# A change to a kernel

A Trainium2 kernel in raw Bass. Each change is traced through the code before it is run; then its result is given, and at the end why.

## The inputs

From the reference program:

~~~python
D_MODEL = 1024
BATCH = 1
SEQ = 1024
DEPTH = 2
N_A = max(1, DEPTH // 2)
N_B = DEPTH - N_A
D_CONV = D_MODEL
CONV_K = 3
N_HEADS = 16
HEAD_DIM = D_MODEL // N_HEADS
D_ATTN = N_HEADS * HEAD_DIM
Q_BLOCK = 128
EPS = 1e-6
DEPTH_2 = 1
CHUNK = 64
POOL_WINDOWS = (2, 4, 8, 16)
N_POOL_GROUPS = len(POOL_WINDOWS)
POOL_GROUP_DIM = D_MODEL // 8
POOL_DIM = N_POOL_GROUPS * POOL_GROUP_DIM
N_HEADS_2 = 8
HEAD_DIM_2 = D_MODEL // 16
V_HEAD_DIM = 2 * HEAD_DIM_2
QK_DIM = N_HEADS_2 * 2 * HEAD_DIM_2
V_DIM = N_HEADS_2 * V_HEAD_DIM
IN_DIM = POOL_DIM + 2 * QK_DIM + V_DIM
D_FF = 4 * D_MODEL
N_BRANCHES = 2
_drawn_inputs = setup_inputs
def setup_inputs(seed=0):
    out = dict(first_inputs(seed))
    for name, value in second_inputs(seed + 1).items():
        if name != "x":
            out[name + "_2"] = value
    return out
def setup_inputs(seed=0):
    import zlib
    import numpy as np
    out = dict(_drawn_inputs(seed))
    spreads = {}
    factors = {'a_mod_b': 3.24,
     'a_norm_g': 3.092,
     'kv_mod_b': 8.0,
     'kv_norm_g': 8.0,
     'b_mod_b': 7.354,
     'b_norm_g': 8.0,
     'g_k_2': 3.519,
     'g_sub_2': 2.973,
     'b_gate_2': 8.0,
     'pool_scale_2': 3.918}
    for name, (base, spread) in spreads.items():
        noise = np.random.default_rng([zlib.crc32(name.encode()), seed]).standard_normal(out[name].shape)
        drawn = base * np.exp(spread * noise) if base else spread * noise
        out[name] = __import__('jax').numpy.asarray(drawn.astype(out[name].dtype))
    for name, factor in factors.items():
        out[name] = (out[name] * factor).astype(out[name].dtype)
    return out
~~~

## The kernel

This version passes the check below. Parts that the changes do not touch are left out, as marked.

~~~python
from contextlib import ExitStack
import numpy as np
import concourse.bass as bass
from concourse import mybir
F32 = mybir.dt.float32
F32R = mybir.dt.float32r
ALU = mybir.AluOpType
ACT = mybir.ActivationFunctionType
AX_X = mybir.AxisListType.X
ds = bass.ds
P = 128
D = 1024
S = 1024
KT = D // P
ST = S // P
HALF = 512
# ... lines 17 to 19 left out
HD = 64
# ... lines 21 to 23 left out
C_KV = C_AOUT + KT
C_QZ = C_KV + 2 * KT
C_BOUT = C_QZ + 2 * KT
# ... lines 27 to 33 left out
C_FF = C_WO + KT
# ... lines 35 to 46 left out
K_ID, K_TRI, K_BD, K_DIST, K_LAM = 0, 128, 256, 384, 384 + S
NC_ = K_LAM + 4 * HD
# ... lines 49 to 55 stand in the diff
_at = (1, 1, 1)
for _name, *_k in _USES:
# ... lines 58 to 65 left out
        self.eng, self.sem, self.n = eng, sem, 0
# ... lines 67 to 81 left out
def blocks_of(t, g):
    return range(4 * g, min(t + 1, 4 * g + 4))
GROUPS = np.cumsum([len(range(0, t + 1, 4)) for t in range(ST)]).tolist()
# ... lines 85 to 91 stand in the diff
    with ExitStack() as ctx:
        def sem(name):
# ... lines 94 to 100 stand in the diff
            return t
        X_AT = at[0]
        X = place("X", KT * S)
        HH = place("HH", KT * S, F32R)
        HL = place("HL", KT * S, F32R)
        WR0 = place("WR0", D)
# ... lines 107 to 119 stand in the diff
        NLAM = place("NLAM", 1)
        GQ8 = place("GQ8", 1)
        GS8 = place("GS8", 1)
        ATT0 = at[0]
        TMP = [place(f"TMP{i}", S + (0 if i in (2, 3) else PADW)) for i in range(5)]
        T = [t[:, 0:S] for t in TMP]
# ... lines 126 to 137 stand in the diff
        YPL = place("YPL", 4 * S, F32R, r)
        MXH = place("MXH", 4 * S, F32R, r)
        MXL = place("MXL", 4 * S, F32R, r)
# ... lines 141 to 158 stand in the diff
        dQR, dKR, dVR = ([nc.alloc_sbuf_tensor_at(f"d{n}{i}", [P, S], F32, offset=a[i]) for i in range(2)]
                         for n, a in zip(("QR", "KR", "VR"), raw_at))
        dSQ, dRS, dP1 = (place("d" + n, S, F32, r) for n in ("SQ", "RS", "P1"))
# ... lines 162 to 166 left out
        PS = ctx.enter_context(nc.psum_tensor("PS", [P, 8 * HALF], F32))
        PAIR = [PS[:, p * S:(p + 1) * S] for p in range(4)]
        OSUM = (S + HALF, 2 * S + HALF)
        TB = 3 * S
# ... lines 171 to 182 stand in the diff
            return t[:, i * S:(i + 1) * S] if isinstance(i, int) else t[:, ds(i * S, S)]
        def col(t, i):
# ... lines 185 to 194 left out
        w_hi = sem("w_hi")
        w_lo = sem("w_lo")
        chunk_done = sem("chunk_done")
        free = [sem(f"free{p}") for p in range(3)]
# ... lines 199 to 219 left out
        kv_vh = sem("kv_vh")
        st_k = sem("st_k")
        st_v = sem("st_v")
        b_ld = sem("b_ld")
        b_sg = sem("b_sg")
# ... lines 225 to 231 stand in the diff
        b_atl = sem("b_atl")
        b_av = sem("b_av")
        b_o = sem("b_o")
        b_st = sem("b_st")
# ... lines 236 to 275 left out
        def _(sp):
# ... lines 277 to 306 left out
            sp.wait_ge(sq_added, 2 * KT)
            with sp.Fori(0, KT) as i:
# ... lines 309 to 322 stand in the diff
                    if k >= 4:
# ... lines 324 to 330 stand in the diff
            load_w(C_QZ + 3)
            def attention_b(j, par, first=False):
                load_w(2 * j + (C_QZ + 4))
                if not first:
                    sp.wait_ge(b_o, ST * j)
                    sp.dma_start(row(y_b, j - 1), bZS[1 - par][:, :]).then_inc(b_st, 16)
                load_kv(j + 1, 1 - par)
                load_w(2 * j + (C_QZ + 5))
            attention_b(0, 0, first=True)
            with sp.Fori(0, (KT - 2) // 2) as i:
                for m in range(2):
                    attention_b(2 * i + (1 + m), 1 - m)
            sp.wait_ge(b_o, ST * (KT - 1))
            sp.wait_ge(b_st, 16 * (KT - 2))
            operand_back(y_b, "y")
            sp.wait_ge(b_o, ST * KT)
            for k in range(KT):
                sp.dma_start(kt(X, k), x_b[k]).then_inc(ld_xr, 16)
            with sp.Fori(0, KT) as c:
                load_w(c + (C_BOUT + 2))
            with sp.Fori(0, 4) as c:
                load_w(c + (C_POOL + 2))
            with sp.Fori(0, KT // 2) as i:
                for m in range(2):
# ... lines 355 to 357 left out
                    sp.dma_start(row(g_a, 2 * i + m), T[2]).then_inc(ga_st, 16)
# ... lines 359 to 411 left out
        def _(pe):
# ... lines 413 to 418 left out
            def step(c, slot, pair, RH, RL, k, nk=KT):
                if k == 0:
                    pe.wait_ge(w_hi, c + 1)
                    pe.wait_ge(w_lo, c + 1)
                b = slice(k * P, (k + 1) * P)
                last = mm3(pair * S, WH[slot][:, b], WL[slot][:, b], RH, RL, k, k == 0, k == nk - 1)
                if k == nk - 1:
                    last.then_inc(chunk_done, 1)
# ... lines 427 to 457 left out
            for k in range(KT):
                pe.wait_ge(sq, k + 1)
                for h in (HALF, 0) if k == KT - 1 else (0, HALF):
                    last = pe.matmul(PS[:, 2 * S + h:2 * S + h + HALF], ONES[:, :], T[2 + k % 2][:, h:h + HALF],
# ... lines 462 to 478 left out
            def kv_chunks(i, first=False):
                def turn_values():
                    pe.wait_ge(free[0], i + (u[0] + 1))
                    pe.wait_ge(free[2], i + u[2])
                    for t in range(ST):
                        b = slice(t * P, (t + 1) * P)
                        last = pe.transpose(PS[:, 2 * S + t * P:2 * S + (t + 1) * P], VST[:, b], IDF[:, :])
# ... lines 486 to 488 left out
                else:
                    chunk(2 * i + C_KV, 0, 0, i + u[0])
                    pe.wait_ge(free[1], i + u[1])
                    for k in range(KT):
                        if k == 2:
                            turn_values()
                        step(2 * i + (C_KV + 1), 1, 1, HH, HL, k)
# ... lines 496 to 508 stand in the diff
                if t == 1:
                    parts = [parts[i] for i in (0, 3, 4, 5, 1, 2)]
                for i, (kb, v, a) in enumerate(parts):
                    r = 1 if kb == t else 0
                    last = pe.matmul(PS[:, OB + (2 * n + r) * P:OB + (2 * n + 2) * P], v[:, kb * P:(kb + 1) * P],
                                     a[:, (2 * kb + r) * P:(2 * kb + 2) * P], start=(i == 0), stop=(i == len(parts) - 1))
                return last
            def next_chunk(c, slot, name, k):
                if k == 0:
                    pe.wait_ge(free[0], USED["bout" if name == "y" else name][0])
                pe.wait_ge(f_lo, FILL[name] + k + 1)
                step(c, slot, 0, HH, HL, k)
# ... lines 521 to 577 stand in the diff
                    attention_b(2 * i + (1 + m), 1 - m)
            attention_b(KT - 1, 1, fill=False)
# ... lines 580 to 594 left out
            for g in range(4):
# ... lines 596 to 601 left out
                last = mm3((g % 2) * S, WH[cg % 2][:, b], WL[cg % 2][:, b], MXH, MXL, g, True, True)
# ... lines 603 to 632 left out
                def turn(s, g):
                    if s < 0 and first or g >= len(GROUP_BLOCKS[s % ST]):
                        return
                    pe.wait_ge(d_a, ST * j + (s + 1))
                    if not (first and s == 0 and g == 0):
                        pe.wait_ge(d_atl, NG * j + (group_index(s) + g))
                    for n, kb in enumerate(blocks_of(s % ST, g)):
                        last = pe.transpose(PS[:, TB + n * P:TB + (n + 1) * P], dP0[s % 2][:, kb * P:(kb + 1) * P], IDF[:, :])
                    last.then_inc(d_t, 1)
# ... lines 642 to 672 left out
                def steps(n):
                    nonlocal k
                    for _ in range(n if fill else 0):
                        c = k // KT
                        if k % KT == 0:
                            pe.wait_ge(free[0], used + (1 + c))
                        step(3 * j + (C_QKV2 + 3 + c), (C_QKV2 + 3 * par + 3 + c) % 2, 0, HH, HL, k % KT)
                        k += 1
# ... lines 681 to 735 left out
        def _(act):
# ... lines 737 to 752 left out
            def operand_hi(name, k, own):
                if k < KT - 2:
                    times = (1 + (k % 4 < 2)) * (name == "ab") + k // 4 + 1
                    act.wait_ge(back[k % 4], 16 * times)
                src = STG[name][k % 4] if k < KT - 2 else own[k % 2]
                act.activation(kt(HH, k), src[:, :], ACT.Identity).then_inc(f_hi, 1)
            def split_w1():
                act.wait_ge(ld_w, 32)
                act.activation(WH[1][:, :], WR0[:, :], ACT.Identity).then_inc(w_hi, 1)
            act.wait_ge(ld_cb, 16)
            act.activation(TP, CB, ACT.Sigmoid).then_inc(s_sig, 1)
# ... lines 764 to 769 stand in the diff
                    act.wait_ge(sq_added, k - 1)
# ... lines 771 to 776 left out
            with act.Fori(0, KT) as j:
                act.wait_ge(chunk_done, 4 * j + 2)
# ... lines 779 to 804 left out
            with act.Fori(0, KT) as i:
                act.wait_ge(chunk_done, 2 * i + (C_KV + 2))
# ... lines 807 to 814 stand in the diff
                split_w(2 * i + (C_KV + 3), 1)
            fill_hi("qz", 5 * KT)
            act.wait_ge(f_lo, FILL["qz"] + KT)
            act.wait_ge(chunk_done, C_QZ + 2)
            act.activation(bQH[0][:, :], PAIR[0], ACT.Identity).then_inc(b_qh, 1)
            split_w(C_QZ + 2, 0)
# ... lines 821 to 863 stand in the diff
            with act.Fori(0, (KT - 2) // 2) as i:
                for m in range(2):
                    attention_b(2 * i + (1 + m), 1 - m)
# ... lines 867 to 956 left out
                def turned(s, g):
                    if s < 0 and first or g >= len(GROUP_BLOCKS[s % ST]):
                        return
                    bl = blocks_of(s % ST, g)
                    act.wait_ge(d_t, NG * j + (group_index(s) + g + 1))
                    if g == 0 and s % 2 == 0 and not (first and s < 4):
                        act.wait_ge(d_av, ST // 2 * j + s // 2 - 1)
                    act.activation(at_blocks(ATH[s // 2 % 2], s % 2, bl[0], bl[-1] + 1), turned_blocks(len(bl)),
                                   ACT.Identity).then_inc(d_ath, 1)
# ... lines 966 to 1054 left out
        def _(dve):
# ... lines 1056 to 1060 left out
            def low(dst, value, high):
                return dve.tensor_tensor(dst, value, high.bitcast(F32), ALU.subtract)
# ... lines 1063 to 1087 left out
            def operand_lo(name, k, own):
                dve.wait_ge(f_hi, FILL[name] + k + 1)
                src = STG[name][k % 4] if k < KT - 2 else own[k % 2]
                low(kt(HL, k), src[:, :], kt(HH, k)).then_inc(f_lo, 1)
# ... lines 1092 to 1094 left out
                if done:
                    ins.then_inc(mod_ready, 1)
# ... lines 1097 to 1103 stand in the diff
            dve.wait_ge(s_sig, 1)
            dve.tensor_tensor(CB, CB, TP, ALU.mult).then_inc(s_sc, 1)
            dve.wait_ge(s_sc, 1)
            def modulation(dst, weights):
                dve.tensor_tensor_reduce(out=weights, in0=weights, in1=CB, scale=1.0, scalar=0.0, op0=ALU.mult, op1=ALU.add,
                                         accum_out=dst).then_inc(mod_done, 1)
# ... lines 1110 to 1156 left out
            def new_residual(name, base, gate, added):
                links(dve.memset(T[1], 0.0))
                with dve.Fori(0, KT // 2) as i:
                    for m in range(2):
# ... lines 1161 to 1163 left out
                        if gate is None:
                            dve.tensor_tensor(x, PAIR[s], x, ALU.add).then_inc(free[s], 1)
                        else:
                            mul_add(x, PAIR[s], col(MOD, 2 * i + (gate + m)), x).then_inc(free[s], 1)
                        add_square(2 * i + (added + m), T[1], T[2 + m])
            new_residual("aout", C_AOUT, 2 * KT, KT)
            dve.wait_ge(mod_ready, 1)
# ... lines 1171 to 1177 stand in the diff
            dve.wait_ge(f_lo, FILL["qz"] + KT)
            for c in bC:
                links(dve.memset(c[:, S:S + 1], 1.0))
            def queries_lo(j, par):
                dve.wait_ge(b_qh, j + 1)
                low(bQL[par][:, :], PAIR[0], bQH[par][:, :]).then_inc(free[0], 1)
            def gate(j, par):
                pair = 1 if isinstance(j, int) and j == 0 else 0
                dve.wait_ge(b_sg, j + 1)
                dve.tensor_tensor(bZS[par][:, :], PAIR[pair], bZS[par][:, :], ALU.mult).then_inc(free[pair], 1)
            queries_lo(0, 0)
# ... lines 1189 to 1230 stand in the diff
                for m in range(2):
                    attention_b(2 * i + (1 + m), 1 - m)
# ... lines 1233 to 1258 left out
            for g, w in enumerate(POOL_W):
# ... lines 1260 to 1262 left out
                while sh < w:
                    dst = TMP[1] if cur is not TMP[1] else TMP[0]
# ... lines 1265 to 1306 left out
                def turned(s, g):
                    if s < 0 and first or g >= len(GROUP_BLOCKS[s % ST]):
                        return
                    bl = blocks_of(s % ST, g)
                    dve.wait_ge(d_ath, NG * j + (group_index(s) + g + 1))
                    b = (s % 2, bl[0], bl[-1] + 1)
                    low(at_blocks(ATL[s // 2 % 2], *b), turned_blocks(len(bl)), at_blocks(ATH[s // 2 % 2], *b)).then_inc(d_atl, 1)
                def outputs(s):
                    if s % 2 == 0 or s < 0 and first:
                        return
                    o = OB + s // 2 % 2 * 2 * P
                    t = s % ST
                    dve.wait_ge(d_av, ST // 2 * j + (s + 1) // 2)
                    if s == 1 and not first:
                        dve.wait_ge(d_st, 16 * j)
                    dve.tensor_copy(dOT[par if s >= 0 else nxt][:, (t - 1) * P:(t + 1) * P], PS[:, o:o + 2 * P]).then_inc(d_o, 1)
# ... lines 1323 to 1377 left out
            for n in range(KT):
                s = n % 2
                gate, part = T[n % 2], T[2 + n % 2]
# ... lines 1381 to 1406 left out
        def _(pool):
            def split_w(c, slot):
                pool.wait_ge(w_hi, c + 1)
                pool.tensor_tensor(WL[slot][:, :], WR0[:, :], WH[slot][:, :].bitcast(F32), ALU.subtract).then_inc(w_lo, 1)
            last = C_QZ + 3
            with pool.Fori(0, last // 2) as i:
                for m in range(2):
# ... lines 1414 to 1433 stand in the diff
                        split_w(2 * i + (first + m), (first + m) % 2)
                if (last - first) % 2:
                    split_w(last - 1, (last - 1) % 2)
            def halve_bias(par):
                pool.tensor_scalar(dBIAS[par][:, :], dBIAS[1 - par][:, :], 0.5, None, ALU.mult).then_inc(d_bias, 1)
# ... lines 1439 to 1462 left out
def kernel(**inputs):
# ... lines 1464 to 1466 left out
    ain, kv, qz = _chunks(f["a_w_in"][0]), _chunks(f["w_kv"]), _chunks(f["b_w_qz"][0])
    win, gate = _chunks(f["w_in_2"][0]), _chunks(f["w_gate_2"][0])
# ... lines 1469 to 1498 left out
    cols = {
        "mod_b": np.concatenate([f["a_mod_b"][0], f["kv_mod_b"], f["b_mod_b"][0]]),
        "a_g": f["a_norm_g"], "kv_g": f["kv_norm_g"], "b_g": f["b_norm_g"], "conv": f["a_conv_w"][0],
        "final_g": f["final_norm_g"], "mix_g": f["g_mix_2"], "pool_scale": f["pool_scale_2"],
        "gq": two(f["g_q_2"][0]), "gk": two(f["g_k_2"][0]), "gsub": f["g_sub_2"], "b_gate": f["b_gate_2"],
        "ffn_g": f["g_ffn_2"],
# ... lines 1505 to 1528 left out
~~~

## The check

Each version is built for the chip and then run in the instruction-level simulator with its race detector on. The run must end, and the outputs must be finite and agree with the reference within bounds. A version can fail by a data race, a semaphore race, a deadlock, NaN or inf, wrong values, a read of memory that it has not written, or a refusal by the build. The simulator fills memory that was never written with NaN and refuses most reads of bytes that still belong to an earlier tile.

## Change 1, to the kernel above

~~~diff
--- before.py
+++ after.py
@@ -49,7 +49,7 @@
 POOL_W = (2, 4, 8, 16)
 PADW = 16
 LAMBDA_INIT = 0.2
-_USES = (("ain", 16, 16, 0), ("aout", 4, 4, 0), ("kv", 8, 8, 8), ("qz", 15, 65, 64),
+_USES = (("ain", 16, 16, 0), ("aout", 4, 4, 0), ("kv", 8, 8, 8), ("qz", 1, 65, 64),
          ("bout", 4, 4, 0), ("pool", 2, 2, 0), ("ga", 4, 4, 0), ("gp", 8, 8, 0),
          ("qkv2", 24, 64, 0), ("ab", 4, 4, 0), ("wo", 4, 4, 0), ("ff", 32, 32, 0))
 USED = {}
@@ -85,7 +85,13 @@
 NG = GROUPS[-1]
 D_STEPS = (0, 3, 3, 2, 3, 5, 3, 5)
 GROUP_BLOCKS = [[blocks_of(t, g) for g in range(1 + t // 4)] for t in range(ST)]
-B_STEPS = (1, 2, 2, 1, 1, 1, 0, 0) * 2
+B_FILL = ((2, 3, 2, 1, 0), (5, 0, 3, 0, 0), (4, 0, 2, 1, 1), (5, 2, 4, 0, 0),
+          (6, 2, 3, 2, 0), (8, 3, 4, 0, 0), (9, 0, 0, 4, 5), (8, 4, 3, 0, 0))
+B_HALF = {2: 0, 4: 1, 6: 2, 7: 3}
+NB = 2 * NG
+def pair_group(t, h, g=0):
+    t0 = t % ST
+    return NB * ((t - t0) // ST) + 2 * (GROUPS[t0] - len(GROUP_BLOCKS[t0])) + h * len(GROUP_BLOCKS[t0]) + g
 def group_index(s):
     return NG * (s // ST) + (GROUPS[s % ST - 1] if s % ST else 0)
 def block_kernel(nc, xt, cb, vecs, consts, mods, wst, out):
@@ -94,7 +100,7 @@
             return ctx.enter_context(nc.semaphore(name))
         at = [nc.sbuf_base]
         def place(name, cols, dt=F32, where=at):
-            where[0] = (where[0] + 31) // 32 * 32
+            where[0] = (where[0] + 127) // 128 * 128
             t = nc.alloc_sbuf_tensor_at(name, [P, cols], dt, offset=where[0])
             where[0] += cols * 4
             assert where[0] <= nc.sbuf_usable_end, (name, where[0] - nc.sbuf_usable_end)
@@ -107,13 +113,15 @@
         WH = [place(f"WH{i}", D, F32R) for i in range(2)]
         WL = [place(f"WL{i}", D, F32R) for i in range(2)]
         VEC = place("VEC", NV)
-        at[0] = (at[0] + 31) // 32 * 32
+        at[0] = (at[0] + 127) // 128 * 128
         MOD_AT = at[0]
         MOD = place("MOD", N_MODS)
         COEF = place("COEF", 4 * KT + 32)
         IDF = place("IDF", P)
         IDR = place("IDR", P, F32R)
         TRIR = place("TRIR", P, F32R)
+        IDRS = place("IDRS", P, F32R)
+        TRIRS = place("TRIRS", P, F32R)
         ONES = place("ONES", P)
         SM = place("SM", 16)
         EPSC = place("EPSC", 1)
@@ -126,12 +134,13 @@
         TP = TMP[4][:, PADW:]
         SCR0 = at[0]
         CB = T[1]
-        MRAW = nc.alloc_sbuf_tensor_at("MRAW", [P, 2 * KT * D], F32, offset=(SCR0 + 31) // 32 * 32)
+        MRAW = nc.alloc_sbuf_tensor_at("MRAW", [P, 2 * KT * D], F32, offset=(SCR0 + 127) // 128 * 128)
         MR = T[0]
         GH = place("GH", KT * S, F32R)
         GL = place("GL", KT * S, F32R)
         r = [SCR0]
-        KSH, KSL, VSH, VSL = (place(n, S, F32R, r) for n in ("KSH", "KSL", "VSH", "VSL"))
+        KSH, KSL = (place(n, S, F32R, r) for n in ("KSH", "KSL"))
+        VS = place("VS", 2 * S, F32R, r)
         VST = place("VST", S, F32, r)
         r = [SCR0]
         YPH = place("YPH", 4 * S, F32R, r)
@@ -141,18 +150,20 @@
         r = [ATT0]
         bQH, bQL = ([place(f"b{n}{i}", S, F32R, r) for i in range(2)] for n in ("QH", "QL"))
         bZS = [place(f"bZS{i}", S, F32, r) for i in range(2)]
-        bKH, bKL, bVH, bVL = ([place(f"b{n}{i}", S, F32R, r) for i in range(2)] for n in ("KH", "KL", "VH", "VL"))
+        bKH, bKL = ([place(f"b{n}{i}", S, F32R, r) for i in range(2)] for n in ("KH", "KL"))
+        bV = [place(f"bV{i}", 2 * S, F32R, r) for i in range(2)]
         bC = [place(f"bC{i}", S + 8, F32, r) for i in range(2)]
-        bB = [place(f"bB{i}", S, F32, r) for i in range(4)]
-        XAT = (X_AT + 31) // 32 * 32
+        bB = [[place(f"bB{i}{h}", S, F32, r) for h in range(2)] for i in range(2)]
+        bOT = place("bOT", 2 * P, F32, r)
+        XAT = (X_AT + 127) // 128 * 128
         ATH = [nc.alloc_sbuf_tensor_at(f"ATH{i}", [P, 2 * S], F32R, offset=XAT + 8 * S * i) for i in range(2)]
         ATL = [nc.alloc_sbuf_tensor_at(f"ATL{i}", [P, 2 * S], F32R, offset=XAT + 8 * S * (2 + i)) for i in range(2)]
         r = [ATT0]
-        slots = (ATT0 + 31) // 32 * 32
+        slots = (ATT0 + 127) // 128 * 128
         STG = {name: [nc.alloc_sbuf_tensor_at(f"STG{name}{i}", [P, S], F32, offset=slots + 4 * S * n)
-                      for i, n in enumerate(places)] for name, places in (("y", (6, 8, 10, 12)), ("ab", (0, 2, 4, 6)))}
+                      for i, n in enumerate(places)] for name, places in (("y", (6, 8, 10, 11)), ("ab", (0, 2, 4, 6)))}
         r = [ATT0]
-        ATT = (ATT0 + 31) // 32 * 32
+        ATT = (ATT0 + 127) // 128 * 128
         dQH, dQL, dKH, dKL, dVH, dVL = ([place(f"d{n}{i}", S, F32R, r) for i in range(2)]
                                         for n in ("QH", "QL", "KH", "KL", "VH", "VL"))
         raw_at = [[ATT + (2 * n + i) * 4 * S for i in range(2)] for n in (1, 3, 5)]
@@ -171,12 +182,19 @@
         OB = 3 * S + HALF
         def scratch(name):
             return nc.dram_tensor(name, [KT, P, S], F32, kind="Internal").ap()
-        k_hi, k_lo, v_hi, v_lo = (scratch(n) for n in ("k_hi", "k_lo", "v_hi", "v_lo"))
+        k_hi, k_lo = (scratch(n) for n in ("k_hi", "k_lo"))
+        v_hl = nc.dram_tensor("v_hl", [KT, P, 2 * S], F32, kind="Internal").ap()
         y_b, m_p, g_a, y_d, x_b, x_d = (scratch(n) for n in ("y_b", "m_p", "g_a", "y_d", "x_b", "x_d"))
         def at_blocks(t, r, lo, hi):
             return t[:, :].rearrange("p (k r q) -> p k r q", r=2, q=P)[:, lo:hi, r, :]
-        def turned_blocks(n):
-            return PS[:, TB:TB + n * P].rearrange("p (k q) -> p k q", q=P)
+        def turned_blocks(n, base=TB):
+            return PS[:, base:base + n * P].rearrange("p (k q) -> p k q", q=P)
+        def turn_bank(t, h, g, single):
+            return TB if single or pair_group(t, h, g) % 2 == 0 else HALF
+        def value_weights(V, kb, h):
+            return V[:, (2 * kb + h) * P:(2 * kb + h + 1) * P]
+        def value_part(n):
+            return VS[:, :].rearrange("p (a l d) -> p a l d", l=2, d=HD)[:, :, n, :]
         def row(t, i):
             return t[i] if isinstance(i, int) else t[ds(i, 1)].rearrange("a p c -> (a p) c")
         def kt(t, i):
@@ -225,7 +243,11 @@
         b_qh = sem("b_qh")
         b_s = sem("b_s")
         b_c = sem("b_c")
-        b_scan = sem("b_scan")
+        b_dn = sem("b_dn")
+        b_dh = sem("b_dh")
+        b_df = sem("b_df")
+        b_oc = sem("b_oc")
+        b_os = sem("b_os")
         b_a = sem("b_a")
         b_t = sem("b_t")
         b_ath = sem("b_ath")
@@ -309,14 +331,13 @@
                 load_w(2 * i + (C_KV + 3))
                 sp.dma_start(row(x_b, i), kt(X, i)).then_inc(st_x, 16)
                 sp.wait_ge(free[2], i + (USED["kv"][2] + 1))
-                sp.dma_start(row(v_hi, i), VSH[:, :].bitcast(F32)).then_inc(st_v, 16)
-                sp.dma_start(row(v_lo, i), VSL[:, :].bitcast(F32)).then_inc(st_v, 16)
+                sp.dma_start(row(v_hl, i), VS[:, :].bitcast(F32)).then_inc(st_v, 16)
                 load_w(2 * i + (C_KV + 4))
                 sp.wait_ge(free[1], i + (USED["kv"][1] + 1))
                 sp.dma_start(row(k_hi, i), KSH[:, :].bitcast(F32)).then_inc(st_k, 16)
                 sp.dma_start(row(k_lo, i), KSL[:, :].bitcast(F32)).then_inc(st_k, 16)
             sp.wait_ge(st_k, KT * 32 + 32)
-            sp.wait_ge(st_v, KT * 32 + 32)
+            sp.wait_ge(st_v, KT * 16 + 16)
             sp.wait_ge(st_x, KT * 16)
             def operand_back(src, name):
                 for k in range(KT - 2):
@@ -324,7 +345,7 @@
                         sp.wait_ge(f_lo, FILL[name] + k - 3)
                     sp.dma_start(STG[name][k % 4][:, :], src[k]).then_inc(back[k % 4], 16)
             def load_kv(j, par):
-                for src, dst in ((k_hi, bKH), (k_lo, bKL), (v_hi, bVH), (v_lo, bVL)):
+                for src, dst in ((k_hi, bKH), (k_lo, bKL), (v_hl, bV)):
                     sp.dma_start(dst[par][:, :].bitcast(F32), row(src, j)).then_inc(b_ld, 16)
             sp.wait_ge(f_lo, FILL["qz"] + KT)
             load_kv(0, 0)
@@ -496,13 +517,6 @@
             kv_chunks(0, first=True)
             with pe.Fori(1, KT) as i:
                 kv_chunks(i)
-            def score_parts(base, rows, q, n, QH, QL, KH, KL, open_bank=None):
-                for l, rr, a in ((QH, KH, True), (QH, KL, False), (QL, KH, False)):
-                    for c0 in range(0, n, HALF):
-                        w = min(HALF, n - c0)
-                        last = pe.matmul(PS[:, base + c0:base + c0 + w], l[rows, q], rr[rows, c0:c0 + w], start=a,
-                                         stop=(l is QL and c0 != open_bank))
-                return last
             def value_sum(t, n, VH, VL):
                 h, l = ATH[n], ATL[n]
                 parts = [(kb, v, a) for kb in (0, t, *range(1, t)) for v, a in ((VH, h), (VH, l), (VL, h))]
@@ -521,57 +535,103 @@
             u = USED["qz"]
             two_chunks(C_QZ, (0, 1), (0, 1), (u[0] + 1, u[1] - 1), (f_lo, FILL["qz"]))
             def attention_b(j, par, fill=True, first=False):
-                def turn(s, g):
-                    if s < 0 and first or g >= len(GROUP_BLOCKS[s % ST]):
+                def turn(t, h):
+                    if t < 0 and first:
                         return
-                    pe.wait_ge(b_a, 2 * ST * j + (s + 1))
-                    if not (first and s == 0 and g == 0):
-                        pe.wait_ge(b_atl, 2 * NG * j + (group_index(s) + g))
-                    for n, kb in enumerate(blocks_of(s % ST, g)):
-                        last = pe.transpose(PS[:, TB + n * P:TB + (n + 1) * P], bB[s % 4][:, kb * P:(kb + 1) * P], IDF[:, :])
-                    last.then_inc(b_t, 1)
-                def scores(s):
-                    h, t = s // ST, s % ST
-                    base = (1 + s % 2) * S
-                    pe.wait_ge(free[1 + s % 2], ST * j + (u[1 + s % 2] + s // 2))
-                    score_parts(base, slice(h * HD, (h + 1) * HD), slice(t * P, (t + 1) * P), (t + 1) * P,
-                                bQH[par], bQL[par], bKH[par], bKL[par], open_bank=t * P // HALF * HALF)
-                    pe.matmul(PS[:, base + t * P:base + (t + 1) * P], IDR[:, :], TRIR[:, :],
-                              start=False, stop=True).then_inc(b_s, 1)
-                def values(s):
-                    if s % 2 == 0 or s < 0 and first:
+                    pe.wait_ge(b_a, 2 * ST * j + (2 * t + h + 1))
+                    for g in range(len(GROUP_BLOCKS[t % ST])):
+                        before = pair_group(t, h, g) - (1 if fill else 0)
+                        if not (first and before <= 0):
+                            pe.wait_ge(b_atl, NB * j + before)
+                        base = turn_bank(t, h, g, not fill)
+                        for n, kb in enumerate(blocks_of(t % ST, g)):
+                            last = pe.transpose(PS[:, base + n * P:base + (n + 1) * P],
+                                                bB[t % 2][h][:, kb * P:(kb + 1) * P], IDF[:, :])
+                        last.then_inc(b_t, 1)
+                def scores(t):
+                    n = (t + 1) * P
+                    q = slice(t * P, (t + 1) * P)
+                    diag = slice(t * P, (t + 1) * P)
+                    for h in range(2):
+                        pe.wait_ge(free[1 + h], ST * j + (u[1 + h] + t))
+                    for i, (l, rr) in enumerate(((bQH, bKH), (bQH, bKL), (bQL, bKH))):
+                        for c0 in range(0, n, HALF):
+                            w = min(HALF, n - c0)
+                            for h in range(2):
+                                rows, base = slice(h * HD, (h + 1) * HD), (1 + h) * S
+                                pe.matmul(PS[:, base + c0:base + c0 + w], l[par][rows, q], rr[par][rows, c0:c0 + w],
+                                          start=i == 0, stop=i == 2 and c0 + w < n)
+                    for ident, tri in ((IDR, TRIR), (IDRS, TRIRS)):
+                        for h in range(2):
+                            rows, base = slice(h * HD, (h + 1) * HD), (1 + h) * S
+                            last = pe.matmul(PS[:, base + t * P:base + (t + 1) * P], ident[rows, :], tri[rows, :],
+                                             start=False, stop=ident is IDRS)
+                            if ident is IDRS:
+                                last.then_inc(b_s, 1)
+                def values(t, h):
+                    if t < 0 and first:
                         return
-                    if not (first and s < 4):
-                        pe.wait_ge(b_o, ST * j + (s + 1) // 2 - 2)
-                    pe.wait_ge(b_atl, 2 * NG * j + group_index(s + 1))
-                    v = par if s >= 0 else 1 - par
-                    value_sum(s % ST, s // 2 % 2, bVH[v], bVL[v]).then_inc(b_av, 1)
-                pe.wait_ge(free[0], (u[0] + 2) if first else 2 * j + (u[0] + 1))
-                pe.wait_ge(b_ld, 64 * j + 64)
+                    if not (first and t < 2):
+                        pe.wait_ge(b_os, ST * j + (t - 1))
+                    pe.wait_ge(b_atl, NB * j + pair_group(t, h, len(GROUP_BLOCKS[t % ST])))
+                    V, t = bV[par if t >= 0 else 1 - par], t % ST
+                    o = OB + 2 * h * P
+                    for i, kb in enumerate((0, t, *range(1, t))):
+                        r = 1 if kb == t else 0
+                        for a in (ATH[h], ATL[h]):
+                            last = pe.matmul(PS[:, o + r * P:o + 2 * P], value_weights(V, kb, h),
+                                             a[:, (2 * kb + r) * P:(2 * kb + 2) * P],
+                                             start=i == 0 and a is ATH[h], stop=i == t and a is ATL[h])
+                    last.then_inc(b_av, 1)
+                if first:
+                    pe.wait_ge(free[0], u[0] + 2)
+                else:
+                    pe.wait_ge(b_df, 4 * j)
+                pe.wait_ge(b_ld, 48 * j + 48)
                 k = 0
                 def steps(n):
                     nonlocal k
                     for _ in range(n if fill else 0):
-                        if k % KT == 0:
-                            pe.wait_ge(free[0], 2 * j + (u[0] + 2 + k // KT))
-                        step(2 * j + (C_QZ + 2 + k // KT), k // KT, 0, HH, HL, k % KT)
+                        half, i = k // (3 * KT), k % (3 * KT)
+                        ci, c0, kb = half // 2, half % 2 * HALF, i // 3
+                        c = 2 * j + (C_QZ + 2 + ci)
+                        if i == 0:
+                            if not (first and half == 0):
+                                pe.wait_ge(b_df, 4 * j + half)
+                            if c0 == 0:
+                                pe.wait_ge(w_hi, c + 1)
+                                pe.wait_ge(w_lo, c + 1)
+                        l, rr = ((WH, HH), (WH, HL), (WL, HH))[i % 3]
+                        last = pe.matmul(PS[:, 0:HALF], l[ci][:, kb * P:(kb + 1) * P],
+                                         rr[:, kb * S + c0:kb * S + c0 + HALF], start=i == 0, stop=i == 3 * KT - 1)
+                        if i == 3 * KT - 1:
+                            last.then_inc(chunk_done if c0 else b_dn, 1)
                         k += 1
-                for s in range(2 * ST):
-                    scores(s)
-                    steps(B_STEPS[s] // 2)
-                    turn(s - 3, 0)
-                    if not fill and 6 <= s < 5 + KT:
-                        next_chunk(C_BOUT, 0, "y", s - 6)
-                    steps(B_STEPS[s] - B_STEPS[s] // 2)
-                    values(s - 4)
-                    turn(s - 3, 1)
+                for t in range(ST):
+                    a, b, c, d, e = B_FILL[t]
+                    scores(t)
+                    steps(a)
+                    turn(t - 1, 0)
+                    steps(b)
+                    turn(t - 1, 1)
+                    if not fill and t >= 3:
+                        if t == 3:
+                            pe.wait_ge(b_df, 4 * (KT - 1))
+                        next_chunk(C_BOUT, 0, "y", t - 3)
+                    steps(c)
+                    if t % 2 == 0:
+                        values(t - 1, 0)
+                        steps(d)
+                        values(t - 1, 1)
+                    steps(e)
                 if fill:
                     return
-                for s in range(2 * ST, 2 * ST + 4):
-                    values(s - 4)
-                    if s < 2 * ST + 3:
-                        turn(s - 3, 0)
-                        turn(s - 3, 1)
+                turn(ST - 1, 0)
+                turn(ST - 1, 1)
+                next_chunk(C_BOUT, 0, "y", 5)
+                next_chunk(C_BOUT, 0, "y", 6)
+                values(ST - 1, 0)
+                values(ST - 1, 1)
             attention_b(0, 0, first=True)
             with pe.Fori(0, (KT - 2) // 2) as i:
                 for m in range(2):
@@ -764,6 +824,10 @@
             act.wait_ge(ld_c, 48)
             act.activation(IDR[:, :], IDF[:, :], ACT.Identity)
             act.activation(TRIR[:, :], T[0][:, 0:P], ACT.Identity)
+            for h in range(2):
+                rows, other = slice(h * HD, (h + 1) * HD), slice((1 - h) * HD, (2 - h) * HD)
+                act.activation(IDRS[rows, :], IDF[other, :], ACT.Identity)
+                act.activation(TRIRS[rows, :], T[0][other, 0:P], ACT.Identity)
             for k in range(KT):
                 act.wait_ge(ld_x[k // 2], 16)
                 if k >= 2:
@@ -807,8 +871,8 @@
                 act.activation(VST[:, :], PAIR[0], ACT.Identity).then_inc(free[0], 1)
                 split_w(2 * i + (C_KV + 2), 0)
                 act.wait_ge(kv_t, i + 1)
-                act.wait_ge(st_v, 32 * i + 32)
-                act.activation(VSH[:, :], PAIR[2], ACT.Identity).then_inc(kv_vh, 1)
+                act.wait_ge(st_v, 16 * i + 16)
+                act.activation(value_part(0), PAIR[2].rearrange("p (a d) -> p a d", d=HD), ACT.Identity).then_inc(kv_vh, 1)
                 act.wait_ge(chunk_done, 2 * i + (C_KV + 3))
                 act.wait_ge(st_k, 32 * i + 32)
                 act.activation(KSH[:, :], PAIR[1], ACT.Identity).then_inc(kv_kh, 1)
@@ -821,43 +885,66 @@
             act.wait_ge(chunk_done, C_QZ + 3)
             act.activation(bZS[0][:, :], PAIR[1], ACT.Sigmoid).then_inc(b_sg, 1)
             def attention_b(j, par, fill=True, first=False):
-                def turned(s, g):
-                    if s < 0 and first or g >= len(GROUP_BLOCKS[s % ST]):
+                def turned(t, h):
+                    if t < 0 and first:
                         return
-                    bl = blocks_of(s % ST, g)
-                    act.wait_ge(b_t, 2 * NG * j + (group_index(s) + g + 1))
-                    if g == 0 and s % 2 == 0 and not (first and s < 4):
-                        act.wait_ge(b_av, ST * j + s // 2 - 1)
-                    act.activation(at_blocks(ATH[s // 2 % 2], s % 2, bl[0], bl[-1] + 1), turned_blocks(len(bl)),
-                                   ACT.Identity).then_inc(b_ath, 1)
-                for s in range(2 * ST):
-                    n = (s % ST + 1) * P
-                    src = PS[:, (1 + s % 2) * S:(1 + s % 2) * S + n]
-                    act.wait_ge(b_s, 2 * ST * j + (s + 1))
-                    if not (first and s < 2):
-                        act.wait_ge(b_a, 2 * ST * j + (s - 1))
-                    act.activation(bC[s % 2][:, S - n:S], src, ACT.Sigmoid, scale=-HD ** -0.5).then_inc(b_c, 1)
-                    turned(s - 3, 0)
-                    act.activation(bB[s % 4][:, 0:n], src, ACT.Sigmoid, scale=HD ** -0.5).then_inc(free[1 + s % 2], 1)
-                    turned(s - 3, 1)
-                    if not fill and 5 <= s < 4 + KT:
-                        operand_hi("y", s - 5, bZS)
-                    if fill and s == 1:
+                    if t % 2 == 0 and not (first and t < 2):
+                        act.wait_ge(b_av, ST * j + (t - 1 + h))
+                    for g in range(len(GROUP_BLOCKS[t % ST])):
+                        bl = blocks_of(t % ST, g)
+                        act.wait_ge(b_t, NB * j + (pair_group(t, h, g) + 1))
+                        act.activation(at_blocks(ATH[h], t % 2, bl[0], bl[-1] + 1),
+                                       turned_blocks(len(bl), turn_bank(t, h, g, not fill)), ACT.Identity).then_inc(b_ath, 1)
+                def weigh(t, h):
+                    n = (t + 1) * P
+                    src = PS[:, (1 + h) * S:(1 + h) * S + n]
+                    act.wait_ge(b_s, 2 * ST * j + (2 * t + h + 1))
+                    act.activation(bB[t % 2][h][:, 0:n], src, ACT.Sigmoid, scale=HD ** -0.5)
+                    act.activation(src, src, ACT.Sigmoid, scale=-HD ** -0.5).then_inc(b_c, 1)
+                def lower(t, h):
+                    if t < 0 and first:
+                        return
+                    act.wait_ge(b_av, ST * j + (t + 1))
+                    if not (first and t < 2):
+                        act.wait_ge(b_o, ST * j + (t - 2 + h))
+                    rows, other = slice(h * HD, (h + 1) * HD), slice((1 - h) * HD, (2 - h) * HD)
+                    act.activation(bOT[rows, :], PS[other, OB + 2 * h * P:OB + 2 * (h + 1) * P], ACT.Identity).then_inc(b_oc, 1)
+                def evict(i):
+                    cols = slice(i % 2 * HALF, (i % 2 + 1) * HALF)
+                    if i % 2 == 0:
+                        act.wait_ge(b_dn, 2 * j + (i // 2 + 1))
+                    else:
+                        act.wait_ge(chunk_done, 2 * j + (C_QZ + 4 + i // 2))
+                    if i < 2:
+                        act.activation(bQH[1 - par][:, cols], PS[:, 0:HALF], ACT.Identity).then_inc(b_dh, 1)
+                    else:
+                        if i == 2 and not first:
+                            act.wait_ge(b_st, 16 * j)
+                        act.activation(bZS[1 - par][:, cols], PS[:, 0:HALF], ACT.Sigmoid).then_inc(b_dh, 1)
+                for t in range(ST):
+                    weigh(t, 0)
+                    if fill and t == 6:
+                        evict(2)
+                    turned(t - 1, 0)
+                    weigh(t, 1)
+                    turned(t - 1, 1)
+                    if fill and t == 1:
                         split_w(2 * j + (C_QZ + 3), 1)
-                    if fill and s == 5:
-                        act.wait_ge(chunk_done, 2 * j + (C_QZ + 4))
-                        act.activation(bQH[1 - par][:, :], PAIR[0], ACT.Identity).then_inc(b_qh, 1)
-                    if fill and s == 9:
+                    if fill and t == 5:
                         split_w(2 * j + (C_QZ + 4), 0)
-                    if fill and s == 13:
-                        act.wait_ge(chunk_done, 2 * j + (C_QZ + 5))
-                        if not first:
-                            act.wait_ge(b_st, 16 * j)
-                        act.activation(bZS[1 - par][:, :], PAIR[0], ACT.Sigmoid).then_inc(b_sg, 1)
+                    if not fill and t >= 2:
+                        operand_hi("y", t - 2, bZS)
+                    if t % 2 == 0:
+                        lower(t - 1, 0)
+                        lower(t - 1, 1)
+                    if fill and t in (2, 4, 7):
+                        evict(B_HALF[t])
                 if not fill:
-                    for s in range(2 * ST - 3, 2 * ST):
-                        turned(s, 0)
-                        turned(s, 1)
+                    turned(ST - 1, 0)
+                    turned(ST - 1, 1)
+                    operand_hi("y", 6, bZS)
+                    lower(ST - 1, 0)
+                    lower(ST - 1, 1)
                     act.wait_ge(b_o, ST * KT)
                     operand_hi("y", KT - 1, bZS)
             attention_b(0, 0, first=True)
@@ -1097,7 +1184,7 @@
             dve.memset(ONES[:, :], 1.0).then_inc(chunk_done, 1)
             dve.memset(EPSC[:, :], EPS).then_inc(free[0], 1)
             dve.memset(GQ8[:, :], 0.0).then_inc(st_k, 32)
-            dve.memset(GS8[:, :], 0.0).then_inc(st_v, 32)
+            dve.memset(GS8[:, :], 0.0).then_inc(st_v, 16)
             dve.memset(NLAM[:, :], 0.0).then_inc(free[1], 1)
             dve.memset(TMP[4][:, 0:PADW], 0.0).then_inc(free[2], 1)
             dve.memset(SM[:, :], 0.0).then_inc(s_const, 1)
@@ -1171,7 +1258,7 @@
             fill_lo("kv", 2, lambda k: col(COEF, KT + k), 3 * KT)
             with dve.Fori(0, KT) as i:
                 dve.wait_ge(kv_vh, i + 1)
-                low(VSL[:, :], PAIR[2], VSH[:, :]).then_inc(free[2], 1)
+                low(value_part(1), PAIR[2].rearrange("p (a d) -> p a d", d=HD), value_part(0)).then_inc(free[2], 1)
                 dve.wait_ge(kv_kh, i + 1)
                 low(KSL[:, :], PAIR[1], KSH[:, :]).then_inc(free[1], 1)
             fill_lo("qz", 2, lambda k: col(COEF, 2 * KT + k), 5 * KT)
@@ -1189,42 +1276,58 @@
             gate(0, 0)
             dve.wait_ge(free[1], USED["qz"][1])
             def attention_b(j, par, fill=True, first=False):
-                def turned(s, g):
-                    if s < 0 and first or g >= len(GROUP_BLOCKS[s % ST]):
+                def turned(t, h):
+                    if t < 0 and first:
                         return
-                    bl = blocks_of(s % ST, g)
-                    dve.wait_ge(b_ath, 2 * NG * j + (group_index(s) + g + 1))
-                    b = (s % 2, bl[0], bl[-1] + 1)
-                    low(at_blocks(ATL[s // 2 % 2], *b), turned_blocks(len(bl)), at_blocks(ATH[s // 2 % 2], *b)).then_inc(b_atl, 1)
-                def outputs(s):
-                    if s % 2 == 0 or s < 0 and first:
+                    for g in range(len(GROUP_BLOCKS[t % ST])):
+                        bl = blocks_of(t % ST, g)
+                        dve.wait_ge(b_ath, NB * j + (pair_group(t, h, g) + 1))
+                        b = (t % 2, bl[0], bl[-1] + 1)
+                        low(at_blocks(ATL[h], *b), turned_blocks(len(bl), turn_bank(t, h, g, not fill)),
+                            at_blocks(ATH[h], *b)).then_inc(b_atl, 1)
+                def left(t, h):
+                    n = (t + 1) * P
+                    dve.wait_ge(b_c, 2 * ST * j + (2 * t + h + 1))
+                    if not (first and t == 0):
+                        dve.wait_ge(b_a, 2 * ST * j + (2 * t + h - 1))
+                    c = PS[:, (1 + h) * S:(1 + h) * S + n][:, ::-1]
+                    dve.tensor_tensor_scan(bC[h][:, S - n:S][:, ::-1], c, EPSC[:, 0:1].broadcast_to([P, n]), 1.0,
+                                           ALU.mult, ALU.bypass).then_inc(free[1 + h], 1)
+                def outputs(t, h):
+                    if t < 0 and first:
                         return
-                    h, t = s % (2 * ST) // ST, s % ST
-                    rows, b = slice(h * HD, (h + 1) * HD), slice((t - 1) * P, (t + 1) * P)
-                    y = bZS[par if s >= 0 else 1 - par][rows, b]
-                    o = OB + s // 2 % 2 * 2 * P
-                    dve.wait_ge(b_av, ST * j + (s + 1) // 2)
-                    dve.tensor_tensor(y, PS[rows, o:o + 2 * P], y, ALU.mult).then_inc(b_o, 1)
-                for s in range(2 * ST):
-                    n = (s % ST + 1) * P
-                    dve.wait_ge(b_c, 2 * ST * j + (s + 1))
-                    c = bC[s % 2][:, S - n:S]
-                    dve.tensor_tensor_scan(c[:, ::-1], c[:, ::-1], c[:, ::-1], 1.0, ALU.mult, ALU.bypass).then_inc(b_scan, 1)
-                    turned(s - 3, 0)
-                    outputs(s - 4)
-                    turned(s - 3, 1)
-                    if not fill and 5 <= s < 4 + KT:
-                        operand_lo("y", s - 5, bZS)
-                    if fill and s == 5:
-                        queries_lo(j + 1, 1 - par)
-                    if fill and s == 13:
-                        gate(j + 1, 1 - par)
+                    rows = slice(h * HD, (h + 1) * HD)
+                    dve.wait_ge(b_oc, ST * j + (t + h))
+                    dve.tensor_tensor(bOT[rows, :], PS[rows, OB + 2 * h * P:OB + 2 * (h + 1) * P], bOT[rows, :],
+                                      ALU.add).then_inc(b_os, 1)
+                def evict(i):
+                    cols = slice(i % 2 * HALF, (i % 2 + 1) * HALF)
+                    dve.wait_ge(b_dh, 4 * j + (i + 1))
+                    if i < 2:
+                        low(bQL[1 - par][:, cols], PS[:, 0:HALF], bQH[1 - par][:, cols]).then_inc(b_df, 1)
+                    else:
+                        z = bZS[1 - par][:, cols]
+                        dve.tensor_tensor(z, PS[:, 0:HALF], z, ALU.mult).then_inc(b_df, 1)
+                for t in range(ST):
+                    left(t, 0)
+                    if fill and t == 6:
+                        evict(2)
+                    turned(t - 1, 0)
+                    left(t, 1)
+                    turned(t - 1, 1)
+                    if not fill and t >= 2:
+                        operand_lo("y", t - 2, bZS)
+                    if t % 2 == 0:
+                        outputs(t - 1, 0)
+                        outputs(t - 1, 1)
+                    if fill and t in (2, 4, 7):
+                        evict(B_HALF[t])
                 if not fill:
-                    for s in range(2 * ST, 2 * ST + 4):
-                        outputs(s - 4)
-                        if s < 2 * ST + 3:
-                            turned(s - 3, 0)
-                            turned(s - 3, 1)
+                    turned(ST - 1, 0)
+                    turned(ST - 1, 1)
+                    operand_lo("y", 6, bZS)
+                    outputs(ST - 1, 0)
+                    outputs(ST - 1, 1)
                     operand_lo("y", KT - 1, bZS)
             attention_b(0, 0, first=True)
             with dve.Fori(0, (KT - 2) // 2) as i:
@@ -1414,20 +1517,39 @@
                     split_w(2 * i + m, m)
             split_w(last - 1, (last - 1) % 2)
             u = USED["qz"]
-            def attention_b(j, fill):
-                for s in range(2 * ST):
-                    n = (s % ST + 1) * P
-                    pool.wait_ge(b_scan, 2 * ST * j + (s + 1))
-                    pool.wait_ge(free[1 + s % 2], ST * j + (u[1 + s % 2] + s // 2 + 1))
-                    b = bB[s % 4][:, 0:n]
-                    pool.tensor_tensor(b, b, bC[s % 2][:, S - n + 1:S + 1], ALU.mult).then_inc(b_a, 1)
-                    if fill and s == 1:
+            def attention_b(j, par, fill=True, first=False):
+                def gated(t, h):
+                    if t < 0 and first:
+                        return
+                    rows, b = slice(h * HD, (h + 1) * HD), slice((t % ST - 1) * P, (t % ST + 1) * P)
+                    y = bZS[par if t >= 0 else 1 - par][rows, b]
+                    pool.wait_ge(b_os, ST * j + (t + h))
+                    pool.tensor_tensor(y, bOT[rows, :], y, ALU.mult).then_inc(b_o, 1)
+                if first:
+                    pool.wait_ge(free[1], u[1])
+                for t in range(ST):
+                    n = (t + 1) * P
+                    for h in range(2):
+                        pool.wait_ge(free[1 + h], ST * j + (u[1 + h] + t + 1))
+                        b = bB[t % 2][h][:, 0:n]
+                        pool.tensor_tensor(b, b, bC[h][:, S - n + 1:S + 1], ALU.mult).then_inc(b_a, 1)
+                    if t == 2 and not first:
+                        pool.wait_ge(b_df, 4 * j)
+                    if t % 2 == 0:
+                        gated(t - 1, 0)
+                        gated(t - 1, 1)
+                    if fill and t == 1:
                         split_w(2 * j + (C_QZ + 3), 1)
-                    if fill and s == 9:
+                    if fill and t == 5:
                         split_w(2 * j + (C_QZ + 4), 0)
-            with pool.Fori(0, KT - 1) as j:
-                attention_b(j, True)
-            attention_b(KT - 1, False)
+                if not fill:
+                    gated(ST - 1, 0)
+                    gated(ST - 1, 1)
+            attention_b(0, 0, first=True)
+            with pool.Fori(0, (KT - 2) // 2) as i:
+                for m in range(2):
+                    attention_b(2 * i + (1 + m), 1 - m)
+            attention_b(KT - 1, 1, fill=False)
             def splits(first, last):
                 with pool.Fori(0, (last - first) // 2) as i:
                     for m in range(2):
~~~

### Trace

1. Hunks in order.
- `_USES`: qz free[0] uses go from 15 to 1. `B_FILL`, `B_HALF`, `NB` and `pair_group` replace `B_STEPS`.
- Placement alignment becomes 128 bytes. `IDRS` and `TRIRS` are added.
- `VSH/VSL` become one `VS`, `bVH/bVL` become `bV`, `bB` is indexed [t%2][h], `bOT` is new, and one y stage slot moves from 12 to 11.
- DRAM `v_hl` replaces two tensors. `turn_bank` picks bank 6 or bank 1.
- Semaphores b_dn, b_dh, b_df, b_oc and b_os replace b_scan.
- SP: one 16-count store of V, three K/V loads.
- PE: both heads of a block are interleaved, half-chunks go in bank 0, and value sums use packed weights.
- ACT: sigmoid in place in PSUM, `lower`, `evict`. DVE: scan from PSUM, `outputs`, `evict`. Pool: product and `gated`.

2. Counts of free[0]. `queries_lo(0, 0)` gives the only qz increment, since `evict` increments b_df; that matches 1. The lines building `USED` are left out. Suppose `u[0] + 2` came out too low: would scores start before bQL[0] is ready? `scores(0)` also waits free[1] >= u[1], which old and new code treat as the value after `gate(0, 0)`, issued on DVE behind `queries_lo`. VectorE is strict FIFO, so bQL[0] and pair 0 are covered.

3. Space. Region from ATT0: 14 slots (57344) + bC 2 × 4224 + bB 16384 + bOT 1024 = 83200 bytes. The TMP set with GH and GL takes 20864 + 65536 = 86400, so the b region is not the largest of these. Below ATT0, X, HH, HL, WR0, WH and WL take 118784 and the small constants about 4.9 KB, NV being unseen. That is near 210 KB against about 212,800. An exact total needs NV and the base, which are left out; growth is about 1.7 KB.

4. y slots. bKH0 = 6, bKL0 = 8, bV0 = 10 and 11. All are parity 0, while the last head has parity 1. SP waits `b_o >= ST * (KT - 1)`, so head 6 no longer needs them. The new number 11 is right.

5. V packing. `value_part(n)` puts column a·128 + n·64 + d with a = 2·kb + h. `value_weights` takes columns (2kb+h)·128 onward: hi in output partitions 0-63, lo in 64-127. ATH plus ATL are accumulated, then `lower` and `outputs` add the two halves for rows h. All four products are present. Store counts: memset 16, then 16 per trip; the waits are 16i + 16 and 144. Loads: 3 × 16 = 48 per head, and PE waits 48j + 48.

6. Mask. Rows 0-63 of `IDR`/`TRIR` give output rows 0-63 for h = 0; `IDRS`/`TRIRS` hold the other half, copied by ACT. Both halves are summed for each head. Earlier banks get stop at i == 2; the last bank is closed by `stop=ident is IDRS`. The two row tiles write different pairs, so the row-tile bank rule is kept.

7. Filler. Sums per t: 8, 8, 8, 11, 13, 15, 18, 15, total 96 = 4 × 24. Half 0 ends at t=2, half 1 at t=4 (48), half 2 at t=6 after `a` (63 + 9 = 72), half 3 at t=7. `evict(2)` sits before `turned(5, 0)`, and PE does `steps(9)` before `turn(5, 0)`: no cycle. Half 3 starts in `steps(d)` at t=6 and waits 4j+3, given by `evict(2)`. chunk_done: 2j + C_QZ + 4 is one past the initial memset count plus C_QZ + 2 + 2j chunks, as needed. Slot 1 is rewritten at t=1, after the previous half 3 was evicted; slot 0 at t=5, after half 1.

8. Scores loop. PE waits u+t on free[1+h], given by `left(t-1, h)`. ACT writes bB and then src in place; b_c follows, and ScalarE is strict FIFO. DVE scans src into bC[h] after b_a 2t+h−1, the Pool product of (t−1, h). Pool waits free u+t+1. bB[t%2][h] is rewritten by ACT at t; `turned(t-2, h)` already waited on its b_t. Closed at t=0 too, where nothing earlier exists.

9. Turn banks. In filled heads consecutive groups alternate banks 6 and 1, with PE waiting atl − 1. NB = 24 is even, so parity carries over heads. For t=-1, pair_group gives −24 + 20 + 2h + g, the last four groups. In the last head `single` puts all in bank 6 and waits for every earlier group. bout chunk steps then own banks 0 and 1, starting at t=3, past the last use of bank 1, after b_df 28.

10. Value bank 7. b_av: `values(1, h)` gives 8j+1+h. `turned(2, h)` waits 8j+1+h, and `lower(1, h)` waits 8j+2, so PE has finished both halves of the bank. `values(1, ·)` waits b_os 8j, meaning `outputs(-1, ·)` is complete. The second start clears bits only, and h0's sum is complete by then. bOT: `lower(1, h)` waits b_o 8j−1+h, exactly `gated(-1, h)`; for t=-1 the value 8j−3+h is `gated(5, h)`.

11. Do ACT and DVE meet in bank 7? `outputs(1, 0)` waits b_oc 8j+1, reached after `lower(1, 0)`. It reads partitions 0-63, columns of h0. ACT may at that moment run `lower(1, 1)`, reading partitions 0-63, columns of h1. These are two reads of one bank and quadrant by two engines with no order between them. The Trainium skill's PSUM page counts read against read as a collision on the chip. The bytes are disjoint and neither access writes, so it is no data race in the plain sense. Whether the simulator's detector counts it, the printed lines do not show. This stays open as the main danger.

12. Outputs and gate. `gated` waits b_os 8j+t+h and reads bZS, which is gated before b_df 4j (waited at t=2) or before free[1] >= u[1] for head 0. bZS[1-par] is rewritten by `evict(2)` after b_st 16j. In the last head `operand_hi("y", 6)` reads bZS[0]; ACT passed b_o 56 in `lower(1, 1)`. y chunks: k = 0..4, then 5 and 6 on PE; 0..5, 6, 7 on ACT and DVE, as before.

13. Legality. The scan has one PSUM input and one SBUF input. Pool operands are all SBUF. ACT writes fp32 to PSUM. Partition starts are 0 or 64, and each two-input operation has both on the same rows. Nothing is refused here.

14. Weighing. Every byte-level hazard and every count closes, and no cycle appears. The riskiest new access is `lower(t, 1)` beside `outputs(t, 0)` in bank 7: writes are shut out by `act.wait_ge(b_av, ST * j + (t + 1))` and `b_os`, leaving reads of disjoint columns. The forecast is a pass, with a bank-conflict report as the chief alternative.

Verdict before the run: it passes the check (chance of passing: 62 in 100).

### Result

The version failed with a data race.

~~~text
PsumBankConflict: PSUM bank conflict (core 0): DVE READ(PS) and the earlier Activation READ(PS) both use PSUM bank 7, partitions 0-31, and nothing orders them: the earlier instruction is Activation instruction #179 and engine DVE is only synchronized with Activation instructions through #178.
Prior Instruction I-7410 : ACT Activation wait:S[b_av]>=2 out=[dt.float32@bOT_105_set+16384:[[256, 64], [1, 256]]] in=[dt.float32@PS_set+3840:[[4096, 64], [1, 256]], 0, 1, 0] func=ActivationFunctionType.Identity  update:S[b_oc]++1
Current Instruction I-9635 : DVE TensorTensor wait:S[b_oc]>=1 out=[dt.float32@bOT_105_set:[[256, 64], [1, 256]]] in=[dt.float32@PS_set+3584:[[4096, 64], [1, 256]], dt.float32@bOT_105_set:[[256, 64], [1, 256]]] op=AluOpType.add  update:S[b_os]++1
~~~

## Trying a fix

Step 11 found this. Activation instruction #179, I-7410, is `lower(1, 1)`; DVE I-9635 is `outputs(1, 0)`. Its b_oc >= 1 covers only #178, leaving both reads of bank 7 unordered. Waiting for `t + 1` covers both lowers, which need only earlier `outputs`.

~~~diff
--- before.py
+++ after.py
@@ -1298,5 +1298,5 @@
                         return
                     rows = slice(h * HD, (h + 1) * HD)
-                    dve.wait_ge(b_oc, ST * j + (t + h))
+                    dve.wait_ge(b_oc, ST * j + (t + 1))
                     dve.tensor_tensor(bOT[rows, :], PS[rows, OB + 2 * h * P:OB + 2 * (h + 1) * P], bOT[rows, :],
                                       ALU.add).then_inc(b_os, 1)
~~~

Both Activation reads of bank 7 now end before either DVE read starts. `lower(t, 1)` waits for `gated(t - 2, 1)`, not for this `outputs`, so no cycle forms. For t = -1 the count is 8j, already reached by both lowers. No count or space total changes. The remaining risk is a later fault in the large change that stopped here first, such as filler timing or the hand-over to bout. Chance of passing: 77 in 100.

The patched version failed with a data race.

~~~text
RaceCondition: Serialization hazard (Pool instruction with Q7 core 4 reading SBUF partitions 64-79 then Pool instruction with Q7 core 0 reading SBUF partitions 64-79): the earlier instruction is Pool instruction #99 and engine Pool is only synchronized with Pool instructions through #96 when the current instruction issues; two Q7 cores both reading, or both writing, the same 16 SBUF partitions at the same time can corrupt data and hang the Pool engine (seen on trn2 hardware). Make the Pool engine wait for the earlier instruction's completion before it issues the current one.
Earlier instruction:
I-11662 :  PL TensorTensor wait:S[free2]>=12 out=[dt.float32@bB01_102_set:[[1024, 128], [1, 384]]] in=[dt.float32@bB01_102_set:[[1024, 128], [1, 384]], dt.float32@bC1_100_set+641:[[1032, 128], [1, 384]]] op=AluOpType.mult  update:S[b_a]++1
Current instruction:
[cut]
~~~

### A second try, on top of the first

The first fault is gone; one it hid now shows. Pool #99, I-11662, is the product for t = 2, h = 1: bB01, 384 columns, all 128 partitions, so core 4 has 64-79. The current instruction is cut, likely `gated(1, 1)`: its `rows` start at 64, making that block core 0's. Its b_os wait proves Pool only through #96. The change set this off by moving the gate to Pool with `rows` per head. Conversely, the next full product or `split_w` follows the half gate with the same exchange of cores. One gate over all partitions, after both `outputs`, keeps each core on its block and cures both directions. It must raise b_o by 2 to keep the counts; `lower` then waits for the even count `t - 1`.

~~~diff
--- before.py
+++ after.py
@@ -907,5 +907,5 @@
                     act.wait_ge(b_av, ST * j + (t + 1))
                     if not (first and t < 2):
-                        act.wait_ge(b_o, ST * j + (t - 2 + h))
+                        act.wait_ge(b_o, ST * j + (t - 1))
                     rows, other = slice(h * HD, (h + 1) * HD), slice((1 - h) * HD, (2 - h) * HD)
                     act.activation(bOT[rows, :], PS[other, OB + 2 * h * P:OB + 2 * (h + 1) * P], ACT.Identity).then_inc(b_oc, 1)
@@ -1519,11 +1519,11 @@
             u = USED["qz"]
             def attention_b(j, par, fill=True, first=False):
-                def gated(t, h):
+                def gated(t):
                     if t < 0 and first:
                         return
-                    rows, b = slice(h * HD, (h + 1) * HD), slice((t % ST - 1) * P, (t % ST + 1) * P)
-                    y = bZS[par if t >= 0 else 1 - par][rows, b]
-                    pool.wait_ge(b_os, ST * j + (t + h))
-                    pool.tensor_tensor(y, bOT[rows, :], y, ALU.mult).then_inc(b_o, 1)
+                    b = slice((t % ST - 1) * P, (t % ST + 1) * P)
+                    y = bZS[par if t >= 0 else 1 - par][:, b]
+                    pool.wait_ge(b_os, ST * j + (t + 1))
+                    pool.tensor_tensor(y, bOT[:, :], y, ALU.mult).then_inc(b_o, 2)
                 if first:
                     pool.wait_ge(free[1], u[1])
@@ -1537,6 +1537,5 @@
                         pool.wait_ge(b_df, 4 * j)
                     if t % 2 == 0:
-                        gated(t - 1, 0)
-                        gated(t - 1, 1)
+                        gated(t - 1)
                     if fill and t == 1:
                         split_w(2 * j + (C_QZ + 3), 1)
@@ -1544,6 +1543,5 @@
                         split_w(2 * j + (C_QZ + 4), 0)
                 if not fill:
-                    gated(ST - 1, 0)
-                    gated(ST - 1, 1)
+                    gated(ST - 1)
             attention_b(0, 0, first=True)
             with pool.Fori(0, (KT - 2) // 2) as i:
~~~

Every printed attention instruction on Pool now starts at partition 0 and spans 128, so no block changes cores. Four gates of 2 give b_o 8 per head, matching SP's waits. `lower(t, 0)` waits for `gated(t - 2)`, whose inputs come from earlier `lower` and `outputs` calls, so no cycle forms. Space is unchanged. A later hidden fault, in the last head or its hand-over, remains the main risk. Chance of passing: 74 in 100.

The patched version passed the check.

The run confirms both cures together, though not on a chip; the even count in `lower` was never tested alone, and the odd one would be met by the same update. "need only earlier `outputs`" is false: `lower` waits for PE by `b_av` and Pool by `b_o`. Nor do all inputs of `gated` come from `lower` and `outputs`: `bZS` comes from `gate` or from `evict` in the head before. The merged gate gives up starting head 0's half before head 1's sum is ready. The rest of the change stays.

## Why change 1 failed

The first deciding rule stands in the message and on the skill's PSUM page: two engines may not touch one bank and quadrant unordered, even when both only read. Before the change ACT never read bank 7 in this phase. DVE's `outputs` alone read the value sums, between PE's `b_av` and `b_o`.

The first repair uncovered a second fault, which is one of Pool alone. The Q7 cores are counted from the start partition of the operand, and one Pool instruction following another is no barrier between cores. The message cuts the second instruction, but core 0 on partitions 64-79 means a start at 64, which among the printed Pool instructions only `gated(t, 1)` has. Before the change the gate ran on DVE, and the Pool instructions of `attention_b` all began at partition 0.

A chip would be harmed if the reads overlap, and they may: the end of `lower(1, 0)` lets DVE start while `lower(1, 1)` is next on ACT. The PSUM page measured read against read as raising `PSUM_COLLISION`, mostly with wrong data. This kernel was not run on a chip.

The trace in hindsight. Step 11 traced the right pair of reads, then said "it is no data race in the plain sense" and left the detector's rule open. Step 14 named the pair as the riskiest new access, yet forecast a pass on its "leaving reads of disjoint columns".

The assumption was that disjoint bytes and the absence of a write could excuse the overlap. The PSUM page, cited in step 11 itself, includes reads against reads and disjoint columns. No left-out line was needed, and the fault was certain on the printed counts.

The trace missed the second fault. Step 13 noted that "Partition starts are 0 or 64" and asked only whether the build refuses such operands. It did not ask which Q7 core then serves partitions 64-79. Step 14's "Every byte-level hazard and every count closes" does not reach this fault, since the two instructions touch different bytes of the same partitions. The patched version removes both faults.

The recounts of steps 3, 7, 8 and 10 hold for the version that they trace. Step 8's "where nothing earlier exists" is true of the first head only; in later heads the same waits reach back into the head before.

To carry over. When two engines use one PSUM bank, list every pair of their accesses by bank and 32-partition quadrant. Require that a semaphore wait, or a chain of waits, orders each pair in the same quadrant, even where the columns are disjoint and nothing is written. When work moves to Pool, compare the start partitions of Pool instructions that no completed wait separates as well: where their partitions overlap, a different start can give the same 16 partitions to another core.
